# A change to a kernel

A Trainium2 kernel in raw Bass. Each change is traced through the code before it is run; then its result is given, and at the end why.

## The inputs

From the reference program:

~~~python
D_MODEL = 2048
BATCH = 1
SEQ = 256
DEPTH = 1
PLE_DIM = 256
MIX_WIDTH = D_MODEL
HG_KEY = 128
HG_VAL = 128
HG_WIDTH = MIX_WIDTH // 2
HG_HEADS = HG_WIDTH // HG_KEY
ATT_HEAD_DIM = 128
ATT_WIDTH = MIX_WIDTH - HG_WIDTH
ATT_HEADS = ATT_WIDTH // ATT_HEAD_DIM
DILATED_BRANCHES = ((128, 1), (512, 4), (2048, 16))
ATT_BLOCK = 128
CHUNK = 64
D_FF = 5632
CONV_WIDTH = 3
EPS = 1e-6
IN_SIZES = (HG_WIDTH, HG_WIDTH, HG_WIDTH, HG_WIDTH, ATT_WIDTH, ATT_WIDTH, ATT_WIDTH)
IN_COLS = sum(IN_SIZES)
MEM_LEN = 256
HEAD_DIM = 128
N_CONV_GROUPS = 4
CONV_W = N_CONV_GROUPS * HEAD_DIM
CONV_K = 31
N_FOX_HEADS = 8
FOX_W = N_FOX_HEADS * HEAD_DIM
N_MEM_HEADS = 4
MEM_W = N_MEM_HEADS * HEAD_DIM
MIX_W = CONV_W + FOX_W + MEM_W
Q_BLOCK = 128
FORGET_BIAS_INIT = 2.0
D_IN = 3 * CONV_W + 4 * FOX_W + N_FOX_HEADS + 2 * MEM_W
_drawn_inputs = setup_inputs
def setup_inputs(seed=0):
    out = dict(first_inputs(seed))
    for name, value in second_inputs(seed + 1).items():
        if name != "x":
            out[name + "_2"] = value
    return out
def setup_inputs(seed=0):
    import zlib
    import numpy as np
    out = dict(_drawn_inputs(seed))
    spreads = {}
    factors = {'conv_b': 3.489,
     'mem_2': 3.391,
     'norm_g_2': 4.972,
     'mem_norm_g_2': 8.0,
     'b_f_2': 64.0,
     'conv_b_2': 39.043,
     'conv_ln_g_2': 42.152,
     'conv_ln_b_2': 171.871,
     'w_mem_kv_2': 3.228}
    for name, (base, spread) in spreads.items():
        noise = np.random.default_rng([zlib.crc32(name.encode()), seed]).standard_normal(out[name].shape)
        drawn = base * np.exp(spread * noise) if base else spread * noise
        out[name] = __import__('jax').numpy.asarray(drawn.astype(out[name].dtype))
    for name, factor in factors.items():
        out[name] = (out[name] * factor).astype(out[name].dtype)
    return out
~~~

## The kernel

This version passes the check below. Parts that the changes do not touch are left out, as marked.

~~~python
from contextlib import ExitStack
import numpy as np
import concourse.bass as bass
from concourse import mybir
F32 = mybir.dt.float32
F32R = mybir.dt.float32r
BF16 = mybir.dt.bfloat16
U8 = mybir.dt.uint8
ALU = mybir.AluOpType
ACT = mybir.ActivationFunctionType
AX_X = mybir.AxisListType.X
P = 128
T = 256
D = 2048
KT = D // P
HEADS = 8
MEM_HEADS = 4
GROUPS = 4
TAPS = 31
# ... lines 20 to 27 left out
PARTS = 3
FOX_ROWS = 2 * PARTS * HEADS
QUARTERS = 4
# ... lines 31 to 40 left out
G_FOX, U_FOX = 258, 208
# ... lines 42 to 46 left out
V = {}
# ... lines 48 to 53 left out
        V[name] = at
        at += n
    return at
N_VEC = _vector_columns()
class Chain:
    def __init__(self, eng, sem):
        self.eng, self.sem, self.base, self.j = eng, sem, 0, 0
    def link(self, ins):
        self.j += 1
        ins.then_inc(self.sem, 1)
        self.eng.wait_ge(self.sem, self.base + self.j)
    def enter(self, i, per):
        self.start, self.per = self.base + self.j, per
        self.base, self.j = self.start + i * per, 0
    def leave(self, n):
        assert self.j == self.per, f"{self.sem}: {self.j} steps in the loop's body, {self.per} stated"
        self.base, self.j = self.start + n * self.per, 0
def build(nc, a, out):
    with ExitStack() as ctx:
        def sem(name):
            return ctx.enter_context(nc.semaphore(name))
# ... lines 75 to 88 left out
        vec = sb("vec", [P, N_VEC])
        ident = sb("ident", [P, P])
        ones = sb("ones", [P, P])
        bfox = sb("bfox", [FOX_ROWS, 1])
# ... lines 93 to 95 left out
        rstd = sb("rstd", [P, T])
        acc = sb("acc", [P, T])
        cols = sb("cols", [P, 32])
# ... lines 99 to 101 left out
        mult = sb("mult", [P, 3 * P], BF16)
# ... lines 103 to 108 left out
        act_a = sb("act_a", [P, KT, 2 * T], F32R)
# ... lines 110 to 173 left out
        upad = work2("upad", [P, GROUPS, TAPS - 1 + T])
        uc = work2("uc", [P, GROUPS, T])
        usq = work2("usq", [P, GROUPS, T])
# ... lines 177 to 181 left out
        sg_c = work2("sg_c", [P, GROUPS, T])
# ... lines 183 to 185 left out
        fgx = work2("fgx", [P, T])
        fge = work2("fge", [P, T])
        fvtok = work2("fvtok", [P, 2, P])
        fs = work2("fs", [P, 4 * P])
        fpT = work2("fpT", [P, 4 * P])
        fo = work2("fo", [P, T])
        zf = work2("zf", [FOX_ROWS, T])
        z1 = work2("z1", [FOX_ROWS, T])
        z2 = work2("z2", [FOX_ROWS, T])
        one8 = work2("one8", [FOX_ROWS, T])
        fox_rows = work2("fox_rows", [FOX_ROWS, 2 * HEADS + 2 + PARTS])
        cc = work2("cc", [FOX_ROWS, T])
        cpos = work2("cpos", [FOX_ROWS, T // 2])[:, :].bitcast(BF16)
        cneg = work2("cneg", [FOX_ROWS, T // 2])[:, :].bitcast(BF16)
        cpart = [work2(f"cpart{n}", [FOX_ROWS, T // 2])[:, :].bitcast(BF16) for n in range(2)]
# ... lines 201 to 206 left out
        ps_lev = ctx.enter_context(nc.psum_tensor("ps_lev", [P, 2, 2, T], F32))
        ps_sc = ctx.enter_context(nc.psum_tensor("ps_sc", [P, 2 * T], F32))
        ps_t = ctx.enter_context(nc.psum_tensor("ps_t", [P, 2 * T], F32))
# ... lines 210 to 214 left out
        def s(name):
            if name not in S:
                S[name] = sem(name)
            return S[name]
# ... lines 219 to 235 left out
        def step(name, n):
            kind, before = steps[name]
# ... lines 238 to 242 left out
        def wait(eng, name, n):
            if not (isinstance(n, int) and n == 0):
                eng.wait_ge(s(name), n)
        def output_made(eng, g, o, last, before):
            eng.wait_ge(*((w_used, g + 1) if o == last else (part_made, before + o + 1)))
# ... lines 248 to 263 left out
        def column(name, i, n=1):
            return vec[:, bass.ds(V[name] + i, n)]
        @block.sync
        def _(sp):
# ... lines 268 to 279 left out
            def constant(dst, name, done="consts_in"):
                full = tuple(slice(None) for _ in dst.shape)
                sp.dma_start(dst[full], a[name]).then_inc(s(done), 16)
            sp.dma_start(vec[:, 0:KT], a["vec"][:, 0:KT]).then_inc(s("vec_in"), 16)
# ... lines 284 to 290 left out
            sp.dma_start(vec[:, KT:], a["vec"][:, KT:]).then_inc(s("consts_in"), 16)
# ... lines 292 to 303 left out
            for c in range(2 * QUARTERS):
                load(G_OUT + NS + c, a["w_a"][G_OUT + NS + c], (G_OUT + NS + c) % NS)
                dst, src, done = (mem_again, "memT", "mem_back") if c < QUARTERS else (h, "xT", "x_back")
                q = quarter(c % QUARTERS)
                sp.dma_start(dst[:, q, :], a[src][:, q, :]).then_inc(s(done), 16)
# ... lines 309 to 317 left out
            sp.dma_start(fox_rows[:, :], a["fox_rows"]).then_inc(s("fox_in"), 16)
# ... lines 319 to 324 left out
        def _(act):
            chain = Chain(act, scalar_step)
            link = chain.link
            def hi(start, i, per, j, cells=KT):
                slot = (start + j) % NS
                act.wait_ge(w_landed[slot], i * (16 * per // NS) + 16 * ((start + j) // NS + 1))
                act.activation(whi[:, slot, 0:cells * P], stage[:, slot, 0:cells * P], ACT.Copy).then_inc(w_hi, 1)
            def evac(u, b, ahead=0):
                act.wait_ge(w_used, u + ahead + 1)
                act.wait_ge(out_free, u + 1)
                act.activation(small[:, b, :], ps[:, b, T:2 * T], ACT.Copy).then_inc(small_ready, 1)
            def inverse_root(t, waits, done):
                act.wait_ge(*waits)
                link(act.activation(t, t, ACT.Ln))
                act.activation(t, t, ACT.Exp, scale=-0.5).then_inc(done, 1)
            def norm(t, name):
                inverse_root(t, event(name + "_ms"), event(name + "_norm")[0])
            def split_hi(dst, src, done, scale=1.0):
                act.activation(dst, src, ACT.Copy, scale=scale).then_inc(step(done, 0)[0] if done in steps else s(done), 1)
            act.wait_ge(out_free, 2)
            act.activation(dummy[:, 1:2], dummy[:, 0:1], ACT.Copy)
            def hi_quarter(g, c):
                part = cells_of(c)
                act.activation(whi[:, g, part], stage[:, g, part], ACT.Copy).then_inc(first_done("hi", c), 1)
# ... lines 349 to 368 left out
            def attention_turned(n):
                wait(act, "p_turned", n + 1)
                act.activation(pT[:, :], ps_t[:, 0:3 * P], ACT.Copy).then_inc(s("pT_ready"), 1)
            def attention_out(n):
                wait(act, "att_out", n + 1)
                act.activation(xs_mix[:, bass.ds(HEADS + n, 1), 0:T], ps_b.unsqueeze(1), ACT.Copy).then_inc(s("att_hi"), 1)
            def recurrence_out(n):
                wait(act, "o_done", n + 1)
                act.activation(xs_mix[:, bass.ds(n, 1), 0:T], osb[:, :].unsqueeze(1), ACT.Copy).then_inc(s("o_hi"), 1)
            def mixers_head(i, before=None, memory=True):
# ... lines 379 to 385 left out
                act.activation(ef[:, :], hfx[:, :], ACT.Exp, scale=-1.0).then_inc(s("hf_exp"), 1)
# ... lines 387 to 391 left out
                act.activation(eq[:, :], hqx[:, :], ACT.Exp, scale=-1.0).then_inc(s("hq_exp"), 1)
# ... lines 393 to 407 left out
                act.activation(vtok[:, :, :], ps_t[:, 0:T].rearrange("p (a b) -> p a b", a=2), ACT.Copy).then_inc(s("vtok_ready"), 1)
# ... lines 409 to 415 left out
                act.activation(sT[:, P:2 * P], ps_cross, ACT.Copy).then_inc(s("cross_ready"), 1)
                wait(act, "att_max", i + 1)
                act.activation(sm[:, 0:P], sm[:, 0:P], ACT.Exp, bias=cols[:, 2:3]).then_inc(s("att_exp"), 1)
                act.activation(sm[:, P:3 * P], sm[:, P:3 * P], ACT.Exp, bias=cols[:, 3:4]).then_inc(s("att_exp"), 1)
# ... lines 420 to 426 left out
                act.activation(avtok[:, :, :], ps_t[:, 0:T].rearrange("p (a b) -> p a b", a=2), ACT.Copy).then_inc(s("avtok_ready"), 1)
                wait(act, "hg_lin", i + 1)
                act.activation(eg[:, :], hgx[:, :], ACT.Exp, scale=-1.0).then_inc(s("hg_exp"), 1)
# ... lines 430 to 472 left out
            def first_tap(block, b):
                w = [vec[:, bass.ds(V["conv"] + 4 * block + c, 1)] for c in (2, 3)]
                act.wait_ge(s("up_ready"), block + 1)
                act.activation(cy[:, b, :], upb[:, b, 2:T + 2], ACT.Identity, scale=w[0], bias=w[1])\
                   .then_inc(s("tap_made"), 1)
            def split_gated(pair):
                act.wait_ge(s("gv_done"), pair + 1)
                act.activation(big[:, bass.ds(pair, 1), 0:T], cy[:, 1:2, :], ACT.Copy).then_inc(s("xs_g_hi"), 1)
            def mlp_pairs(i, first=False, last=False):
                for q in range(2):
                    u = U_UP + 4 * i + 2 * q
                    pair = 2 * i + q
# ... lines 485 to 499 left out
                    act.wait_ge(s("gate_conv"), pair + 1)
# ... lines 501 to 507 left out
            def down_pair(i, last=False):
                for j in range(8):
                    if j % 4 == 3:
                        act.wait_ge(w_used, G_DOWN + 8 * i + j + 1)
                        act.wait_ge(out_free, U_DOWN + 2 * i + j // 4 + 1)
                        act.activation(small[:, j // 4, :], ps[:, j // 4, T:2 * T], ACT.Copy).then_inc(small_ready, 1)
# ... lines 514 to 522 left out
            def keep(outputs):
                for o in outputs:
                    output_made(act, G_PE + o // 8, o % 8, 7, o // 8 * 7)
                    act.activation(pe_out[:, o, :], whole_outputs[o % 4], ACT.Copy).then_inc(s("pe_kept"), 1)
            def split_h2(c):
                act.wait_ge(*step("h2_ready", c) if c else (s("h2_first"), 1))
                act.activation(xs_h[:, quarter(c), 0:T], h[:, quarter(c), :], ACT.Copy).then_inc(s("xs_h_hi"), 1)
# ... lines 530 to 541 left out
            act.activation(dummy[:, 0:1], rstd[:, 0:1], ACT.Sigmoid)
            def split_h3(k):
                act.wait_ge(s("h3_ready"), k + 1)
                act.activation(act_a[:, bass.ds(k, 1), 0:T], h[:, bass.ds(k, 1), :], ACT.Copy,
                               scale=column("norm_g_2", k)).then_inc(s("xs_n_hi"), 1)
# ... lines 547 to 556 left out
            with act.Fori(0, 3) as n:
# ... lines 558 to 560 left out
            for n in range(GROUPS):
# ... lines 562 to 565 left out
                if n == 0:
                    norm(rstd[:, :], "h3")
                else:
                    hi(G_CONV, 0, 0, 2 * n + 4)
                act.wait_ge(s("cv_lin"), n + 1)
                act.activation(ce[:, :], cx[:, 1, :], ACT.Sigmoid).then_inc(s("cv_sig"), 1)
                if n == 0:
                    hi(G_CONV, 0, 0, 4)
            act.wait_ge(s("z_abs"), 1)
            act.activation(z1[:, :], z1[:, :], ACT.Exp, scale=-1.0).then_inc(s("z_exp"), 1)
            act.wait_ge(s("z_exp"), 1)
            act.activation(z1[:, :], z1[:, :], ACT.Ln, bias=1.0).then_inc(s("z_ln"), 1)
            def fox_turned(n):
                wait(act, "fp_turned", n + 1)
                act.activation(fpT[:, 0:3 * P], ps_t[:, 0:3 * P], ACT.Copy).then_inc(s("fpT_ready"), 1)
# ... lines 581 to 607 stand in the diff
            def memory_turned(n):
                act.wait_ge(s("mp_turned"), n + 1)
                act.activation(fpT[:, :], ps_t[:, :], ACT.Copy).then_inc(s("mpT_ready"), 1)
            def memory_out(n):
                act.wait_ge(s("mo_done"), n + 1)
                act.activation(xs_y[:, GROUPS + HEADS + n, 0:T], fo[:, :], ACT.Copy).then_inc(s("mo_hi"), 1)
            for n in range(MEM_HEADS):
                u = U_MEM + 2 * n
                evac(u, 0, G_PG - U_PG)
                hi(G_MEM, 0, 0, 2 * n + 3)
                memory_turned(n - 1) if n else fox_turned(HEADS - 1)
                if n == 2:
                    norm(mu[:, :], "uc")
                evac(u + 1, 1, G_PG - U_PG)
# ... lines 622 to 624 left out
                for t in range(2):
                    act.activation(fs[:, t * T:t * T + T], ps_sc[:, t * T:t * T + T], ACT.Exp, bias=cols[:, 20 + t:21 + t],
                                   accum_out=cols[:, 22 + t:23 + t]).then_inc(s("mem_exp"), 1)
                act.wait_ge(s("mg_lin"), n + 1)
                act.activation(fge[:, :], fgx[:, :], ACT.Exp, scale=-1.0).then_inc(s("mg_exp"), 1)
                act.wait_ge(s("mv_turned"), n + 1)
                act.activation(fvtok[:, :, :], ps_b.rearrange("p (a b) -> p a b", a=2), ACT.Copy).then_inc(s("mvtok_ready"), 1)
            act.wait_ge(s("cl_ready"), GROUPS)
            act.activation(usq[:, :, :], uc[:, :, :], ACT.Sigmoid).then_inc(s("cl_sig"), 1)
            for k in range(GROUPS):
                evac(U_CG + k, k % 2, G_CG - U_CG)
                hi(G_CG, 0, 0, k + 3)
                if k == 0:
                    memory_turned(MEM_HEADS - 1)
                    act.wait_ge(s("cs_ready"), 1)
                    act.activation(xs_cv[:, :, 0:T], uc[:, :, :], ACT.Copy).then_inc(s("xs_cv_hi"), 1)
# ... lines 641 to 643 left out
                act.activation(usq[:, k, :], sg_c[:, k, :], ACT.Sigmoid).then_inc(s("cg_sig"), 1)
            for k in range(GROUPS):
                act.wait_ge(s("yc_ready"), k + 1)
                split_hi(xs_y[:, k, 0:T], usq[:, k, :], "xs_yc_hi")
            hi(G_PW, 0, 0, 3)
            with act.Fori(0, 3) as i:
# ... lines 650 to 660 left out
        def _(dve):
            chain = Chain(dve, vector_step)
            link = chain.link
            def lo(start, i, per, j, cells=KT):
                dve.wait_ge(w_hi, i * per + (start + j + 1))
                slot = (start + j) % NS
                part = slice(0, cells * P)
                dve.tensor_tensor(wlo[:, slot, part], stage[:, slot, part], whi[:, slot, part].bitcast(F32),
                                  ALU.subtract).then_inc(w_lo, 1)
            def add(u, b, dst=None):
                dve.wait_ge(small_ready, u + 1)
                dve.tensor_tensor(tmp[:, b, :] if dst is None else dst, ps[:, b, 0:T], small[:, b, :],
                                  ALU.add).then_inc(out_free, 1)
            def scaled(u, b, dst, done, by=None, factor=None):
                dve.wait_ge(out_free, u + 3)
                by = rstd[:, :] if by is None else by
                if factor is None:
                    dve.tensor_tensor(dst, tmp[:, b, :], by, ALU.mult).then_inc(s(done), 1)
                else:
                    dve.scalar_tensor_tensor(out=dst, in0=tmp[:, b, :], scalar=factor, in1=by,
                                             op0=ALU.mult, op1=ALU.mult).then_inc(s(done), 1)
            def logistic(e, exp_done, n):
                dve.wait_ge(s(exp_done), n)
                link(dve.tensor_scalar(e, e, LARGE, 1.0, ALU.min, ALU.add))
                link(dve.reciprocal(e, e))
# ... lines 686 to 688 left out
            def lo_quarter(g, c):
                part = cells_of(c)
                dve.wait_ge(*first_count("hi", g, c))
                dve.tensor_tensor(wlo[:, g, part], stage[:, g, part], whi[:, g, part].bitcast(F32),
                                  ALU.subtract).then_inc(first_done("lo", c), 1)
# ... lines 694 to 719 left out
            def mem_lo(half):
                for k in range(half * KT // 2, (half + 1) * KT // 2):
                    dve.wait_ge(*step("xs_mem_hi", k + 1))
                    dve.scalar_tensor_tensor(out=xs_mem[:, k, T:2 * T], in0=mem_raw[:, k, :],
                                             scalar=column("mem_norm_g_2", k), in1=xs_mem[:, k, 0:T].bitcast(F32),
                                             op0=ALU.mult, op1=ALU.subtract).then_inc(s("xs_mem"), 1)
# ... lines 726 to 731 left out
            def attention_split(n):
                wait(dve, "att_hi", n + 1)
                dve.tensor_tensor(xs_mix[:, bass.ds(HEADS + n, 1), T:2 * T], ps_b.unsqueeze(1),
                                  xs_mix[:, bass.ds(HEADS + n, 1), 0:T].bitcast(F32), ALU.subtract).then_inc(s("att_split"), 1)
# ... lines 736 to 738 left out
            def recurrence_split(n):
                wait(dve, "o_hi", n + 1)
                dve.tensor_tensor(xs_mix[:, bass.ds(n, 1), T:2 * T], osb[:, :].unsqueeze(1),
                                  xs_mix[:, bass.ds(n, 1), 0:T].bitcast(F32), ALU.subtract).then_inc(s("mix_done"), 1)
            diag = sT[:, :].rearrange("p (c t) -> p c t", c=3)[:, 0:3:2, :]
            def place_levels(i, levels):
                for n in levels:
# ... lines 746 to 749 left out
                    mask, made = lmask[:, n, :].rearrange("p (c t) -> p c t", c=2), ps_lev[:, n // 2 % 2, n % 2, :]
                    if n == 0:
                        dst, made = diag, made.rearrange("p (c t) -> p c t", c=2)
                    else:
                        m = 2 ** (n - 1)
                        dst, mask = odd(diag, m), odd(mask, m)
                        made = made[:, 0:P].rearrange("p (c b m) -> p c b m", c=2, m=m)
                    dve.copy_predicated(dst, mask, made).then_inc(s("lev_used"), 1)
            def mixers_head(i, before=None, memory=True):
# ... lines 759 to 815 left out
                dve.tensor_scalar(cols[:, 2:4], cols[:, 0:2], -1.0, None, ALU.mult).then_inc(s("att_max"), 1)
# ... lines 817 to 828 left out
                dve.tensor_scalar(sm[:, 0:P], sm[:, 0:P], cols[:, 6:7], None, ALU.mult).then_inc(s("p_ready"), 1)
                dve.tensor_scalar(sm[:, P:3 * P], sm[:, P:3 * P], cols[:, 7:8], None, ALU.mult).then_inc(s("p_ready"), 1)
# ... lines 831 to 862 left out
            def add_first(t, scaled, done):
                dve.wait_ge(*step(scaled, 1))
# ... lines 865 to 887 left out
            def conv(block, b, done):
                w = [vec[:, bass.ds(V["conv"] + 4 * block + c, 1)] for c in range(2)]
                dve.wait_ge(s("tap_made"), block + 1)
# ... lines 891 to 894 left out
            def gate(pair):
                conv(2 * pair + 1, 1, "val_conv")
                dve.wait_ge(s("gelu_done"), pair + 1)
                dve.wait_ge(s("val_conv"), pair + 1)
                dve.tensor_tensor(cy[:, 1, :], cy[:, 1, :], gl[:, :], ALU.mult).then_inc(s("gv_done"), 1)
            def split_gated(pair):
                dve.wait_ge(s("xs_g_hi"), pair + 1)
                dve.tensor_tensor(big[:, bass.ds(pair, 1), T:2 * T], cy[:, 1:2, :],
                                  big[:, bass.ds(pair, 1), 0:T].bitcast(F32), ALU.subtract).then_inc(s("xs_g"), 1)
            def mlp_pairs(i, first=False, last=False):
                for q in range(2):
                    u = U_UP + 4 * i + 2 * q
                    pair = 2 * i + q
# ... lines 908 to 940 left out
            for k in range(2):
                dve.wait_ge(s("xs_p_hi"), k + 1)
                dve.tensor_tensor(xs_p[:, k, T:2 * T], p_raw[:, k, :], xs_p[:, k, 0:T].bitcast(F32),
                                  ALU.subtract).then_inc(s("xs_p"), 1)
            down_pair(KT // 2 - 1, last=True)
            def split_h2(c):
                dve.wait_ge(s("xs_h_hi"), c + 1)
                dve.tensor_tensor(xs_h[:, quarter(c), T:2 * T], h[:, quarter(c), :],
                                  xs_h[:, quarter(c), 0:T].bitcast(F32), ALU.subtract).then_inc(s("xs_h"), 1)
# ... lines 950 to 966 left out
            def gated(k, b):
                dve.wait_ge(s("pg_sig"), k + 1)
                link(dve.tensor_tensor(pg_s[:, b:b + 1, :], pg_s[:, b:b + 1, :], pe_out[:, bass.ds(k, 1), :], ALU.mult))
                dve.tensor_tensor(h[:, bass.ds(k, 1), :], h[:, bass.ds(k, 1), :], pg_s[:, b:b + 1, :], ALU.add)\
                   .then_inc(s("h3_ready"), 1)
            def split_h3(k):
                dve.wait_ge(s("xs_n_hi"), k + 1)
                dve.scalar_tensor_tensor(out=act_a[:, bass.ds(k, 1), T:2 * T], in0=h[:, bass.ds(k, 1), :],
                                         scalar=column("norm_g_2", k), in1=act_a[:, bass.ds(k, 1), 0:T].bitcast(F32),
                                         op0=ALU.mult, op1=ALU.subtract).then_inc(s("xs_n"), 1)
            def gate_blocks(i, first=False):
                for j in range(4):
                    k = 4 * i + j
                    add(U_PG + k, j % 2, dst=pg_x[:, j % 2, :])
# ... lines 981 to 986 left out
            with dve.Fori(0, 3) as n:
                chain.enter(n, 4)
                gate_blocks(n + 1)
                chain.leave(3)
            gated(KT - 1, 1)
            split_h3(KT - 1)
            link(dve.memset(upad[:, :, :], 0.0))
            link(dve.memset(one8[:, :], 1.0))
            for n in range(GROUPS):
                u = U_CONV + 2 * n
                add(u, 0)
                if n == 0:
                    dve.wait_ge(*event("h3_summed"))
                    mean_square(ps_b, rstd[:, :], "h3_ms")
                    lo(G_CONV, 0, 0, 3)
                    add(u + 1, 1)
                    dve.wait_ge(s("fox_in"), 3 * 16)
                    dve.tensor_tensor(wfg[:, :, :], wfg[:, :, :],
                                      column("norm_g_2", 0, KT).unsqueeze(2).to_broadcast([P, KT, FOX_ROWS]), ALU.mult).then_inc(s("wfg_ready"), 1)
                    dve.wait_ge(*event("h3_norm"))
                    scaled(u, 0, cx[:, 0, :], "ca_lin")
                    scaled(u + 1, 1, cx[:, 1, :], "cv_lin")
                    lo(G_CONV, 0, 0, 4)
                else:
                    lo(G_CONV, 0, 0, 2 * n + 3)
                    scaled(u, 0, cx[:, 0, :], "ca_lin")
                    add(u + 1, 1)
                    lo(G_CONV, 0, 0, 2 * n + 4)
                    scaled(u + 1, 1, cx[:, 1, :], "cv_lin")
# ... lines 1016 to 1038 stand in the diff
            def fox_split(n):
                wait(dve, "fo_hi", n + 1)
                dve.tensor_tensor(xs_y[:, bass.ds(GROUPS + n, 1), T:2 * T], fo[:, :].unsqueeze(1),
                                  xs_y[:, bass.ds(GROUPS + n, 1), 0:T].bitcast(F32), ALU.subtract).then_inc(s("fo_split"), 1)
            def fox_head(i, before=None):
                u = U_FOX + 4 * i
                add(u, 0)
# ... lines 1046 to 1051 stand in the diff
                add(u + 1, 1)
                lo(G_FOX, i, 4, 4)
                scaled(u + 1, 1, fkT[:, :], "fk2_ready")
                add(u + 2, 0)
                lo(G_FOX, i, 4, 5)
# ... lines 1057 to 1079 stand in the diff
                fox_head(n + 1, n)
                chain.leave(HEADS - 1)
            uc_mean = ps_lev[:, 0, 0, :]
            uc_square = ps_lev[:, 1, 0, :]
            by_mean = mu[:, :].unsqueeze(1).to_broadcast([P, GROUPS, T])
            def memory_gated(n):
                dve.wait_ge(s("mo_ready"), n + 1)
                dve.tensor_tensor(fo[:, :], ps_a, fge[:, :], ALU.mult).then_inc(s("mo_done"), 1)
            def memory_split(n):
                dve.wait_ge(s("mo_hi"), n + 1)
                dve.tensor_tensor(xs_y[:, GROUPS + HEADS + n, T:2 * T], fo[:, :],
                                  xs_y[:, GROUPS + HEADS + n, 0:T].bitcast(F32), ALU.subtract).then_inc(s("mo_split"), 1)
            for n in range(MEM_HEADS):
                u = U_MEM + 2 * n
                if n == 2:
                    dve.wait_ge(*event("usq_summed"))
                    dve.tensor_scalar(mu[:, :], uc_square, 1.0 / (GROUPS * P), EPS, ALU.mult, ALU.add).then_inc(event("uc_ms")[0], 1)
                add(u, 0)
                scaled(u, 0, fqT[:, :], "mq_ready", factor=SCALE)
                lo(G_MEM, 0, 0, 2 * n + 3)
                if n == 3:
                    dve.wait_ge(*event("uc_norm"))
                    link(dve.tensor_tensor(uc[:, :, :], uc[:, :, :], by_mean, ALU.mult))
                    for k in range(GROUPS):
                        dve.tensor_scalar(uc[:, k, :], uc[:, k, :], column("conv_ln_g", k), column("conv_ln_b", k),
# ... lines 1105 to 1108 left out
                link(dve.tensor_reduce(cols[:, 18:20], ps_sc[:, :].rearrange("p (c t) -> p c t", c=2), AX_X, ALU.max))
                dve.tensor_scalar(cols[:, 20:22], cols[:, 18:20], -1.0, None, ALU.mult).then_inc(s("mem_max"), 1)
                scaled(u + 1, 1, fgx[:, :], "mg_lin")
                lo(G_MEM, 0, 0, 2 * n + 4)
                memory_split(n - 1) if n else fox_split(HEADS - 1)
                dve.wait_ge(s("mem_exp"), 2 * n + 2)
                link(dve.reciprocal(cols[:, 24:26], cols[:, 22:24]))
                for t in range(2):
                    dve.tensor_scalar(fs[:, t * T:t * T + T], fs[:, t * T:t * T + T], cols[:, 24 + t:25 + t], None,
                                      ALU.mult).then_inc(s("mp_ready"), 1)
                logistic(fge[:, :], "mg_exp", n + 1)
                link(dve.tensor_tensor(fge[:, :], fge[:, :], fgx[:, :], ALU.mult))
                if n == 0:
                    dve.wait_ge(*event("uc_summed"))
                    link(dve.tensor_scalar(mu[:, :], uc_mean, 1.0 / (GROUPS * P), None, ALU.mult))
                    link(dve.tensor_tensor(uc[:, :, :], uc[:, :, :], by_mean, ALU.subtract))
                    dve.tensor_tensor(usq[:, :, :], uc[:, :, :], uc[:, :, :], ALU.mult).then_inc(s("usq_ready"), 1)
            dve.wait_ge(s("cl_sig"), 1)
            dve.tensor_tensor(uc[:, :, :], uc[:, :, :], usq[:, :, :], ALU.mult).then_inc(s("cs_ready"), 1)
            for k in range(GROUPS):
# ... lines 1129 to 1131 left out
                if k == 1:
                    memory_gated(MEM_HEADS - 1)
                    dve.wait_ge(s("xs_cv_hi"), 1)
                    dve.tensor_tensor(xs_cv[:, :, T:2 * T], uc[:, :, :], xs_cv[:, :, 0:T].bitcast(F32),
                                      ALU.subtract).then_inc(s("xs_cv"), 1)
# ... lines 1137 to 1140 left out
            for k in range(GROUPS + 1):
                if k < GROUPS:
                    output_made(dve, G_PW, k, GROUPS - 1, 14)
                    dve.tensor_tensor(usq[:, k, :], whole_outputs[k], sg_c[:, k, :], ALU.mult).then_inc(s("yc_ready"), 1)
                if k:
                    dve.wait_ge(s("xs_yc_hi"), k)
                    dve.tensor_tensor(xs_y[:, k - 1, T:2 * T], usq[:, k - 1, :], xs_y[:, k - 1, 0:T].bitcast(F32),
                                      ALU.subtract).then_inc(s("xs_yc"), 1)
# ... lines 1149 to 1170 left out
        def _(pool):
            chain = Chain(pool, pool_step)
            link = chain.link
            def halve(t, n, dst, done):
# ... lines 1175 to 1177 left out
                pool.tensor_tensor(dst, t[:, 0, :], t[:, 1, :], ALU.add).then_inc(event(done)[0], 1)
# ... lines 1179 to 1209 left out
            def squares_and_gain(count, tile, sq, ready, done, gain):
                link(pool.memset(acc[:, :], 0.0))
                total = acc[:, :].unsqueeze(1)
                with pool.Fori(0, count) as i:
                    chain.enter(i, 1)
# ... lines 1215 to 1217 left out
                    if gain is not None:
                        g = column(gain, i).unsqueeze(2).to_broadcast([P, 1, T])
                        pool.tensor_tensor(tile(i), tile(i), g, ALU.mult).then_inc(step(done + "_gain", 0)[0], 1)
                    pool.wait_ge(*step(done + "_acc", i + 1))
                    chain.leave(count)
# ... lines 1223 to 1225 left out
            squares_and_gain(KT, lambda i: mixed[:, bass.ds(i, 1), :], sq1[:, :].unsqueeze(1),
                             lambda i: pool.wait_ge(out_free, U_OUT + i + 3), "mixed", "ln_mix_post")
            def residual(t, name):
                by_norm = rstd[:, :].unsqueeze(1).to_broadcast([P, KT // QUARTERS, T])
# ... lines 1230 to 1245 left out
            def token_norm(i):
                for q in range(4):
                    n = 4 * i + q
                    pool.wait_ge(out_free, U_UP + n + 3)
                    wait(pool, "gate_conv" if q % 2 == 0 else "val_conv", 2 * i + q // 2)
                    pool.tensor_tensor(upb[:, q % 2, 2:T + 2], tmp[:, q % 2, :], rstd[:, :], ALU.mult).then_inc(s("up_ready"), 1)
            token_norm(0)
            pool.wait_ge(*event("mem_norm"))
            pool.tensor_tensor(mkv[:, :, :], mkv[:, :, :], rstd_mem[:, :].unsqueeze(1).to_broadcast([P, HEADS, T]),
                               ALU.mult).then_inc(s("mkv_ready"), 1)
            with pool.Fori(0, FT // 2 - 1) as n:
                token_norm(n + 1)
            squares_and_gain(KT, lambda i: y[:, bass.ds(i, 1), :], sq2[:, :].unsqueeze(1),
                             lambda i: pool.wait_ge(out_free, U_DOWN + i + 3), "y", "ln_ffn_post")
            pool.wait_ge(*event("y_norm"))
# ... lines 1261 to 1285 stand in the diff
            link(pool.tensor_tensor(usq[:, 0:2, :], usq[:, 0:2, :], usq[:, 2:4, :], ALU.add))
            pool.tensor_tensor(usq[:, 0, :], usq[:, 0, :], usq[:, 1, :], ALU.add).then_inc(event("usq_sum")[0], 1)
            pool.wait_ge(*event("h3_ms"))
            squares_and_gain(KT - 1, lambda i: h4[:, bass.ds(i, 1), :], sq4[:, 0:1, :],
                             lambda i: pool.wait_ge(s("h4_ready"), i + 1), "h4", "final_g")
            pool.wait_ge(s("h4_last_sq"), 1)
            link(pool.tensor_tensor(h4[:, KT - 1, :], h4[:, KT - 1, :],
                                    column("final_g", KT - 1).to_broadcast([P, T]), ALU.mult))
            pool.wait_ge(*step("h4_gain", KT - 1))
            pool.wait_ge(*event("h4_norm"))
            by_norm = rstd[:, :].unsqueeze(1).to_broadcast([P, KT // QUARTERS, T])
            last = quarter(QUARTERS - 1)
            pool.tensor_tensor(o_out[:, last, :], h4[:, last, :], by_norm, ALU.mult).then_inc(s("o_last"), 1)
        @block.tensor
        def _(pe):
# ... lines 1301 to 1304 left out
            def cells(slot, bank, xs, order, opens=True, closes=True, ready=None):
                for n, c in enumerate(order):
                    if ready is not None:
# ... lines 1308 to 1313 left out
            def whole(start, i, per, j, u, bank, xs, order=tuple(range(KT)), ready=None):
                await_block(start, i, per, j, u)
                cells((start + j) % NS, bank, xs, order, ready=ready).then_inc(w_used, 1)
            def column_sums(dst, srcs, waits, done):
                for n, src in enumerate(srcs):
                    pe.wait_ge(*waits(n))
                    ins = pe.matmul(dst, ones[:, :], src, start=n == 0, stop=n == len(srcs) - 1)
                ins.then_inc(event(done)[0], 1)
            def turn(dst, src, done, inc=1):
                ins = pe.transpose(dst, src, ident[:, :])
                if inc:
                    ins.then_inc(s(done), 1)
            def masked_scores(q, k, terms):
                for t, (c0, c1) in enumerate(((0, P), (P, 3 * P))):
                    rows, n = slice(t * P, t * P + P), c1 - c0
                    for m, (l, r) in enumerate(terms(rows, n)):
# ... lines 1330 to 1332 left out
            def weighted(dst, v, pt):
# ... lines 1334 to 1365 left out
            def mixers_head(i, before=None, memory=True):
# ... lines 1367 to 1369 left out
                def first_whole(g, u, b):
# ... lines 1371 to 1376 left out
                    cells(g, b, act_a, range(KT), ready=ready).then_inc(w_used, 1)
# ... lines 1378 to 1385 left out
                else:
# ... lines 1387 to 1390 left out
                    cells(2, b, act_a, range(KT // 2, KT), opens=False).then_inc(w_used, 1)
# ... lines 1392 to 1410 left out
                if first:
# ... lines 1412 to 1414 left out
                    cells((start + 6) % NS, b, act_a, range(3 * KT // 4, KT), opens=False).then_inc(w_used, 1)
# ... lines 1416 to 1433 left out
            half = len(early) // 2
# ... lines 1435 to 1458 left out
            for j in range(2):
                whole(G_UP, 0, 0, j, U_UP + j, j % 2, act_a, ready=None if j else lambda c: pe.wait_ge(s("xs_u"), c + 1))
# ... lines 1461 to 1463 left out
            cells((G_UP + 2) % NS, 0, act_a, range(KT // 2, KT), opens=False).then_inc(w_used, 1)
# ... lines 1465 to 1480 left out
            def parts(g, outs, last, per, xs, kept=None):
                pe.wait_ge(w_lo, g + 1)
                for o in outs:
                    if kept is not None and kept + o >= len(whole_outputs):
                        pe.wait_ge(s("pe_kept"), kept + o - len(whole_outputs) + 1)
                    place = whole_outputs[o % len(whole_outputs)]
                    for c in range(per):
                        cell = slice((o * per + c) * P, (o * per + c + 1) * P)
# ... lines 1489 to 1498 left out
            for j in range(4):
                whole(G_PG, 0, 0, j, U_PG + j, j % 2, xs_h,
                      ready=None if j else lambda c: pe.wait_ge(s("xs_h"), c * QUARTERS // KT + 1))
            with pe.Fori(0, 3) as i:
                for j in range(4):
                    whole(G_PG + 4, i, 4, j, U_PG + 4 + 4 * i + j, j % 2, xs_h)
            late = KT - 2
            for j in range(2):
                await_block(G_CONV, 0, 0, j, U_CONV + j)
                cells((G_CONV + j) % NS, j, act_a, range(late), closes=False,
                      ready=None if j else lambda c: pe.wait_ge(s("xs_n"), c + 1))
            for j in range(2):
                cells((G_CONV + j) % NS, j, act_a, range(late, KT), opens=False,
                      ready=None if j else lambda c: pe.wait_ge(s("xs_n"), c + 1)).then_inc(w_used, 1)
            column_sums(ps_b, [acc[:, :]], lambda n: step("h3_acc", KT), "h3_summed")
            for j in range(2, 2 * GROUPS):
                whole(G_CONV, 0, 0, j, U_CONV + j, j % 2, act_a)
            pe.wait_ge(s("wfg_ready"), 1)
            for k in range(KT):
                ins = pe.matmul(ps_t[0:FOX_ROWS, 0:T], wfg[:, k, :], h[:, k, :], start=k == 0, stop=k == KT - 1)
            ins.then_inc(s("fl_ready"), 1)
            def fox_turned(n):
                wait(pe, "fp_ready", 2 * n + 2)
                for c in range(3):
                    turn(ps_t[:, c * P:(c + 1) * P], fs[:, c * P:(c + 1) * P], "fp_turned", c == 2)
            def fox_out(n):
                wait(pe, "fvtok_ready", n + 1)
                wait(pe, "fpT_ready", n + 1)
                weighted(ps_a, fvtok, fpT).then_inc(s("fo_ready"), 1)
# ... lines 1528 to 1546 stand in the diff
            fox_head(0)
            with pe.Fori(0, HEADS - 1) as n:
                fox_head(n + 1, n)
            def memory_turned(n):
                pe.wait_ge(s("mp_ready"), 2 * n + 2)
                for t in range(2):
                    for m in range(2):
                        turn(ps_t[:, m * T + t * P:m * T + t * P + P], fs[:, t * T + m * P:t * T + m * P + P],
                             "mp_turned", t and m)
            def memory_out(n):
                pe.wait_ge(s("mvtok_ready"), n + 1)
                pe.wait_ge(s("mpT_ready"), n + 1)
                wait(pe, "mo_done", n)
                pe.matmul(ps_a, fvtok[:, 0, :], fpT[:, 0:T], start=True, stop=False)
                pe.matmul(ps_a, fvtok[:, 1, :], fpT[:, T:2 * T], start=False, stop=True).then_inc(s("mo_ready"), 1)
            column_sums(ps_lev[:, 0, 0, :], [sg_c[:, 2, :]], lambda n: event("uc_sum"), "uc_summed")
            pe.wait_ge(s("mkv_ready"), 1)
            for n in range(MEM_HEADS):
                u = U_MEM + 2 * n
                whole(G_MEM, 0, 0, 2 * n, u, 0, act_a)
                memory_turned(n - 1) if n else fox_turned(HEADS - 1)
                whole(G_MEM, 0, 0, 2 * n + 1, u + 1, 1, act_a)
# ... lines 1569 to 1575 left out
                if n == 1:
                    column_sums(ps_lev[:, 1, 0, :], [usq[:, 0, :]], lambda n: event("usq_sum"), "usq_summed")
            for k in range(GROUPS):
                whole(G_CG, 0, 0, k, U_CG + k, k % 2, act_a)
# ... lines 1580 to 1584 left out
            parts(G_PW, range(GROUPS), GROUPS - 1, GROUPS, xs_cv)
            pe.wait_ge(s("fo_split"), HEADS)
            pe.wait_ge(s("mo_split"), MEM_HEADS)
            order = tuple(range(GROUPS, KT)) + tuple(range(GROUPS))
            with pe.Fori(0, 4) as i:
                for j in range(4):
                    whole(G_OUT2, i, 4, j, U_OUT2 + 4 * i + j, j % 2, xs_y, order,
                          ready=None if j else lambda c: c == 0 and pe.wait_ge(s("xs_yc"), GROUPS))
            column_sums(ps_a, [acc[:, :], sq4[:, 1, :]],
                        lambda n: (s("h4_last_sq"), 1) if n else step("h4_acc", KT - 1), "h4_summed")
def kernel(**inputs):
# ... lines 1596 to 1626 left out
    bfox = np.tile(get["b_f_2"].reshape(HEADS), 2 * PARTS).reshape(FOX_ROWS, 1)
    fox_rows = np.zeros((2, PARTS, HEADS, 2 * HEADS + 2 + PARTS), f32)
# ... lines 1629 to 1632 left out
    fox_rows = fox_rows.reshape(FOX_ROWS, -1)
    cw = np.stack([vector(x) for x in (*get["conv_w"][0], get["conv_b"][0])], axis=2)
    cw = np.stack([cw[:, :FT], cw[:, FT:]], axis=2).reshape(P, 8 * FT)
    taps = np.stack([vector(x) for x in get["conv_w_2"][0]], axis=2).reshape(P, GROUPS * TAPS)
    vec = np.concatenate([
# ... lines 1638 to 1669 left out
~~~

## The check

Each version is built for the chip and then run in the instruction-level simulator with its race detector on. The run must end, and the outputs must be finite and agree with the reference within bounds. A version can fail by a data race, a semaphore race, a deadlock, NaN or inf, wrong values, a read of memory that it has not written, or a refusal by the build. The simulator fills memory that was never written with NaN and refuses most reads of bytes that still belong to an earlier tile.

## Change 1, to the kernel above

~~~diff
--- before.py
+++ after.py
@@ -581,27 +581,53 @@
             def fox_out(n):
                 wait(act, "fo_done", n + 1)
                 act.activation(xs_y[:, bass.ds(GROUPS + n, 1), 0:T], fo[:, :].unsqueeze(1), ACT.Copy).then_inc(s("fo_hi"), 1)
+            def tap_column(tap, k):
+                return vec[:, bass.ds(V["taps"] + k * TAPS + tap, 1)]
+            def first_taps():
+                act.wait_ge(s("u_ready"), GROUPS)
+                for k in range(GROUPS):
+                    act.activation(uc[:, k, :], upad[:, k, 0:T], ACT.Identity, scale=tap_column(0, k),
+                                   bias=column("conv_b_2", k)).then_inc(s("tap_made"), 1)
+            def tap_products(i, j):
+                made = (sg_c, usq)[j % 2]
+                if not (isinstance(i, int) and j <= 2):
+                    act.wait_ge(s("tap_added"), i * 8 + 2 * (j - 2))
+                for k in range(GROUPS):
+                    act.activation(made[:, k:k + 1, :], upad[:, k:k + 1, bass.ds(4 * i + j, T)], ACT.Copy,
+                                   scale=tap_column(4 * i + j, k)).then_inc(s("tap_made"), 1)
             def fox_head(i, before=None):
                 u = U_FOX + 4 * i
                 evac(u, 0, G_PG - U_PG)
                 hi(G_FOX, i, 4, 3)
-                if before is not None:
-                    fox_turned(before)
+                if before is None:
+                    first_taps()
+                else:
+                    tap_products(before, 3)
                 evac(u + 1, 1, G_PG - U_PG)
                 hi(G_FOX, i, 4, 4)
+                if before is None:
+                    tap_products(0, 1)
+                else:
+                    fox_turned(before)
+                    tap_products(before, 4)
                 evac(u + 2, 0, G_PG - U_PG)
                 hi(G_FOX, i, 4, 5)
-                if before is not None:
+                if before is None:
+                    tap_products(0, 2)
+                else:
                     fox_out(before)
-                wait(act, "fox_max", i + 1)
-                act.activation(fs[:, 0:P], fs[:, 0:P], ACT.Exp, bias=cols[:, 10:11], accum_out=cols[:, 12:13]).then_inc(s("fox_exp"), 1)
-                act.activation(fs[:, P:3 * P], fs[:, P:3 * P], ACT.Exp, bias=cols[:, 11:12], accum_out=cols[:, 13:14]).then_inc(s("fox_exp"), 1)
+                    tap_products(before, 5)
                 evac(u + 3, 1, G_PG - U_PG)
                 hi(G_FOX, i, 4, 6)
                 wait(act, "fg_lin", i + 1)
                 act.activation(fge[:, :], fgx[:, :], ACT.Exp, scale=-1.0).then_inc(s("fg_exp"), 1)
                 wait(act, "fv_turned", i + 1)
                 act.activation(fvtok[:, :, :], ps_b.rearrange("p (a b) -> p a b", a=2), ACT.Copy).then_inc(s("fvtok_ready"), 1)
+                wait(act, "fox_max", i + 1)
+                act.activation(fs[:, 0:P], fs[:, 0:P], ACT.Exp, bias=cols[:, 10:11], accum_out=cols[:, 12:13]).then_inc(s("fox_exp"), 1)
+                act.activation(fs[:, P:3 * P], fs[:, P:3 * P], ACT.Exp, bias=cols[:, 11:12], accum_out=cols[:, 13:14]).then_inc(s("fox_exp"), 1)
+                if before is not None:
+                    tap_products(before, 6)
             fox_head(0)
             with act.Fori(0, HEADS - 1) as n:
                 fox_head(n + 1, n)
@@ -1016,23 +1042,24 @@
                 dve.wait_ge(s("cv_sig"), n + 1)
                 dve.wait_ge(s("ca_lin"), n + 1)
                 dve.tensor_tensor(upad[:, n, TAPS - 1:], cx[:, 0, :], ce[:, :], ALU.mult).then_inc(s("u_ready"), 1)
-            dve.wait_ge(s("fl_ready"), 1)
-            link(dve.tensor_tensor(zf[:, :], ps_t[0:FOX_ROWS, 0:T], rstd[0:FOX_ROWS, :], ALU.mult))
-            link(dve.tensor_scalar(zf[:, :], zf[:, :], bfox[:, 0:1], None, ALU.add))
-            link(dve.tensor_scalar(z1[:, :], zf[:, :], -1.0, None, ALU.mult))
-            dve.tensor_tensor(z1[:, :], zf[:, :], z1[:, :], ALU.max).then_inc(s("z_abs"), 1)
-            link(dve.tensor_scalar(zf[:, :], zf[:, :], 0.0, None, ALU.min))
-            dve.wait_ge(s("z_ln"), 1)
-            link(dve.tensor_tensor(z2[:, :], zf[:, :], z1[:, :], ALU.subtract))
-            link(dve.tensor_tensor_scan(cc[:, :], one8[:, :], z2[:, :], 0.0, ALU.mult, ALU.add))
-            for n, (whole_c, left) in enumerate(((cc, z1), (z1, z2))):
-                link(dve.tensor_copy(cpart[n], whole_c[:, :]))
-                link(dve.tensor_tensor(left[:, :], whole_c[:, :], cpart[n], ALU.subtract))
-            keeps = [fox_rows[:, 2 * HEADS + 2 + n:2 * HEADS + 3 + n] for n in range(PARTS)]
-            link(dve.tensor_scalar(cc[:, :], z2[:, :], keeps[2], None, ALU.mult))
-            for n in range(2):
-                link(dve.scalar_tensor_tensor(out=cc[:, :], in0=cpart[n], scalar=keeps[n], in1=cc[:, :],
-                                              op0=ALU.mult, op1=ALU.add))
+            def forget_gate():
+                dve.wait_ge(s("fl_ready"), 1)
+                link(dve.tensor_tensor(zf[:, :], ps_t[0:FOX_ROWS, 0:T], rstd[0:FOX_ROWS, :], ALU.mult))
+                link(dve.tensor_scalar(zf[:, :], zf[:, :], bfox[:, 0:1], None, ALU.add))
+                link(dve.tensor_scalar(z1[:, :], zf[:, :], -1.0, None, ALU.mult))
+                dve.tensor_tensor(z1[:, :], zf[:, :], z1[:, :], ALU.max).then_inc(s("z_abs"), 1)
+                link(dve.tensor_scalar(zf[:, :], zf[:, :], 0.0, None, ALU.min))
+                dve.wait_ge(s("z_ln"), 1)
+                link(dve.tensor_tensor(z2[:, :], zf[:, :], z1[:, :], ALU.subtract))
+                link(dve.tensor_tensor_scan(cc[:, :], one8[:, :], z2[:, :], 0.0, ALU.mult, ALU.add))
+                for n, (whole_c, left) in enumerate(((cc, z1), (z1, z2))):
+                    link(dve.tensor_copy(cpart[n], whole_c[:, :]))
+                    link(dve.tensor_tensor(left[:, :], whole_c[:, :], cpart[n], ALU.subtract))
+                keeps = [fox_rows[:, 2 * HEADS + 2 + n:2 * HEADS + 3 + n] for n in range(PARTS)]
+                link(dve.tensor_scalar(cc[:, :], z2[:, :], keeps[2], None, ALU.mult))
+                for n in range(2):
+                    link(dve.scalar_tensor_tensor(out=cc[:, :], in0=cpart[n], scalar=keeps[n], in1=cc[:, :],
+                                                  op0=ALU.mult, op1=ALU.add))
             def fox_gated(n):
                 wait(dve, "fo_ready", n + 1)
                 dve.tensor_tensor(fo[:, :], ps_a, fge[:, :], ALU.mult).then_inc(s("fo_done"), 1)
@@ -1046,6 +1073,8 @@
                 lo(G_FOX, i, 4, 3)
                 wait(dve, "fsc_ready", i)
                 scaled(u, 0, fqT[:, :], "fq_ready", factor=SCALE)
+                if before is None:
+                    forget_gate()
                 for n, t in enumerate((cpos, cneg)):
                     dve.tensor_scalar(t, cc[:, :], fox_rows[:, bass.ds(i + n * HEADS, 1)],
                                       fox_rows[:, 2 * HEADS + n:2 * HEADS + n + 1], ALU.mult, ALU.add).then_inc(s("c_ready"), 1)
@@ -1057,23 +1086,23 @@
                 scaled(u + 2, 0, fvT[:, :], "fv_ready")
                 if before is not None:
                     fox_gated(before)
+                add(u + 3, 1)
+                lo(G_FOX, i, 4, 6)
+                if before is not None:
+                    fox_split(before)
+                scaled(u + 3, 1, fgx[:, :], "fg_lin")
                 wait(dve, "fsc_ready", i + 1)
                 wait(dve, "fp_turned", i)
                 link(dve.tensor_tensor(fs[:, 0:3 * P], ps_sc[:, 0:3 * P], bias_fox, ALU.add))
                 link(dve.tensor_reduce(cols[:, 8:9], fs[:, 0:P], AX_X, ALU.max))
                 link(dve.tensor_reduce(cols[:, 9:10], fs[:, P:3 * P], AX_X, ALU.max))
                 dve.tensor_scalar(cols[:, 10:12], cols[:, 8:10], -1.0, None, ALU.mult).then_inc(s("fox_max"), 1)
-                if before is not None:
-                    fox_split(before)
-                add(u + 3, 1)
+                logistic(fge[:, :], "fg_exp", i + 1)
+                link(dve.tensor_tensor(fge[:, :], fge[:, :], fgx[:, :], ALU.mult))
                 wait(dve, "fox_exp", 2 * i + 2)
                 link(dve.reciprocal(cols[:, 14:16], cols[:, 12:14]))
                 dve.tensor_scalar(fs[:, 0:P], fs[:, 0:P], cols[:, 14:15], None, ALU.mult).then_inc(s("fp_ready"), 1)
                 dve.tensor_scalar(fs[:, P:3 * P], fs[:, P:3 * P], cols[:, 15:16], None, ALU.mult).then_inc(s("fp_ready"), 1)
-                lo(G_FOX, i, 4, 6)
-                scaled(u + 3, 1, fgx[:, :], "fg_lin")
-                logistic(fge[:, :], "fg_exp", i + 1)
-                link(dve.tensor_tensor(fge[:, :], fge[:, :], fgx[:, :], ALU.mult))
             fox_head(0)
             with dve.Fori(0, HEADS - 1) as n:
                 chain.enter(n, 7)
@@ -1261,25 +1290,20 @@
             residual(y, "y")
             squares_and_gain(KT, lambda i: h[:, bass.ds(i, 1), :], sq3.unsqueeze(1),
                              lambda i: pool.wait_ge(s("h3_ready"), i + 1), "h3", None)
-            pool.wait_ge(s("u_ready"), GROUPS)
-            taps = vec[:, V["taps"]:V["taps"] + GROUPS * TAPS].rearrange("p (k t) -> p k t", k=GROUPS)
-            every = [P, GROUPS, T]
-            def tap_product(dst, tap):
-                return pool.tensor_tensor(dst, upad[:, :, bass.ds(tap, T)],
-                                          taps[:, :, bass.ds(tap, 1)].to_broadcast(every), ALU.mult)
-            tap_product(uc[:, :, :], 0).then_inc(s("tap_done"), 1)
-            pool.wait_ge(s("tap_done"), 1)
-            pool.tensor_tensor(uc[:, :, :], uc[:, :, :], column("conv_b_2", 0, GROUPS).unsqueeze(2).to_broadcast(every),
-                               ALU.add).then_inc(s("tap_done"), 1)
-            with pool.Fori(0, (TAPS - 1) // 2) as i:
-                chain.enter(i, 2)
-                for j, made in enumerate((usq, sg_c)):
-                    pool.wait_ge(s("tap_done"), 2 * i + j + 1)
-                    link(tap_product(made[:, :, :], 2 * i + j + 1))
-                    pool.wait_ge(s("tap_done"), 2 * i + j + 2)
-                    pool.tensor_tensor(uc[:, :, :], uc[:, :, :], made[:, :, :], ALU.add).then_inc(s("tap_done"), 1)
-                chain.leave((TAPS - 1) // 2)
-            pool.wait_ge(s("tap_done"), TAPS + 1)
+            def add_tap(i, j):
+                made = (sg_c, usq)[j % 2]
+                for half in range(2):
+                    pair = slice(2 * half, 2 * half + 2)
+                    pool.wait_ge(s("tap_made"), i * 16 + 4 * j + 2 * half + 2)
+                    if not (isinstance(i, int) and j == 1):
+                        pool.wait_ge(s("tap_added"), i * 8 + 2 * (j - 1) + half - 1)
+                    pool.tensor_tensor(uc[:, pair, :], uc[:, pair, :], made[:, pair, :], ALU.add).then_inc(s("tap_added"), 1)
+            add_tap(0, 1)
+            add_tap(0, 2)
+            with pool.Fori(0, HEADS - 1) as n:
+                for j in range(3, 7):
+                    add_tap(n, j)
+            pool.wait_ge(s("tap_added"), 2 * (TAPS - 1))
             link(pool.tensor_tensor(sg_c[:, 0:2, :], uc[:, 0:2, :], uc[:, 2:4, :], ALU.add))
             pool.tensor_tensor(sg_c[:, 2, :], sg_c[:, 0, :], sg_c[:, 1, :], ALU.add).then_inc(event("uc_sum")[0], 1)
             pool.wait_ge(s("usq_ready"), 1)
@@ -1528,19 +1552,19 @@
             def fox_head(i, before=None):
                 u = U_FOX + 4 * i
                 whole(G_FOX, i, 4, 0, u, 0, act_a)
+                whole(G_FOX, i, 4, 1, u + 1, 1, act_a)
                 if before is not None:
                     fox_turned(before)
-                whole(G_FOX, i, 4, 1, u + 1, 1, act_a)
+                whole(G_FOX, i, 4, 2, u + 2, 0, act_a)
                 if before is not None:
                     fox_out(before)
-                whole(G_FOX, i, 4, 2, u + 2, 0, act_a)
+                whole(G_FOX, i, 4, 3, u + 3, 1, act_a)
                 wait(pe, "c_ready", 2 * i + 2)
                 wait(pe, "fq_ready", i + 1)
                 wait(pe, "fk2_ready", i + 1)
                 wait(pe, "fox_max", i)
                 masked_scores(fqT, fkT, lambda rows, n: ((cpos[:, rows], cneg[:, 0:n]),))\
                     .then_inc(s("fsc_ready"), 1)
-                whole(G_FOX, i, 4, 3, u + 3, 1, act_a)
                 wait(pe, "fv_ready", i + 1)
                 turn(ps_b[:, 0:P], fvT[:, 0:P], None, 0)
                 turn(ps_b[:, P:T], fvT[:, P:T], "fv_turned")
~~~

### Trace

1. The hunks in order.
   - ACT `fox_head`: new `first_taps` (writes `uc`) and `tap_products` (writes `sg_c`/`usq`), counting `tap_made` and waiting on `tap_added`. The `fs` exps move to the end.
   - DVE before the heads: the forget gate becomes the function `forget_gate()` (`zf`, `z1`, `z2`, `cc`, `cpart`; `fl_ready`, `z_abs`, `z_ln`).
   - DVE `fox_head`: calls `forget_gate()` after the first `scaled` of head 0.
   - DVE tail of the head: `add(u + 3)`, `lo 6`, `fg_lin` and the logistic are moved earlier.
   - Pool: tap products removed, `add_tap` added on `tap_made`/`tap_added`.
   - PE `fox_head`: `whole` 1, 2 and 3 are issued earlier.

2. Tap arithmetic. `first_taps` makes 4 increments, each `tap_products` 4. Taps 1 and 2 come in head 0, taps 3 to 6 of index `n` in heads 1 to 7: 2 + 28 = 30 = TAPS - 1. From a zero count, `add_tap(0, 1)` half 0 waits 6: 4 first taps plus k = 0, 1 of tap 1. The last, n = 6, j = 6, half 1, waits 96 + 24 + 2 + 2 = 124 = 4 + 120. The numbers are exact if the semaphore starts at zero.

3. Reuse of the product buffers. Tap 3 overwrites `sg_c` after `tap_added` >= 2, which is both halves of tap 1. Middle case n = 3, j = 4: it waits 24 + 4 = 28, so 14 taps are added, and tap 16 overwrites `usq`, last holding tap 14. On Pool, `i * 8 + 2 * (j - 1) + half - 1` for tap 2 half 0 is 1 and half 1 is 2: the same pair's previous add. These counts hold.

4. Does `tap_made` start at zero? The name already exists: the MLP's `first_tap` does `.then_inc(s("tap_made"), 1)` and DVE's `conv` waits `s("tap_made"), block + 1`. `s(name)` returns one semaphore per name. With D_FF = 5632 there are 44 column blocks for each of gate and value, so 88 blocks and a count of 88 at the end of the MLP. No printed line clears it.

5. Following that: Pool's `wait_ge(s("tap_made"), 6)` is already met, as are all waits up to 88. After the h3 squares, Pool can add `sg_c` into `uc` before `first_taps` has run. The removed block's `pool.wait_ge(s("u_ready"), GROUPS)` no longer holds Pool; ACT's `u_ready` wait does not order Pool either. This is a real fault: the add is not ordered with ACT's writes. Whether it is reported depends on ACT reaching those writes, and on what earlier data lie at those `work2` addresses; that layout is left out.

6. Forget gate order. ACT, before `fox_head(0)`, still issues `act.wait_ge(s("z_abs"), 1)`, then the Exp, then the Ln that counts `z_ln`. No hunk touches those lines. Formerly DVE ran the gate before its own `fox_head(0)`. Now DVE reaches it only after `add(u, 0)`, `lo(G_FOX, i, 4, 3)` and `scaled(u, 0, ...)`. Can DVE get through these while ACT stands at `z_abs`?

7. `add(u, 0)` with u = U_FOX = 208 waits `small_ready` >= 209. The 209th increment is `evac(208, 0)`: `evac` counts one per unit, and the convolution phase's last unit is U_CONV + 7, one below U_FOX, since its eight units precede the heads. In ACT's `fox_head`, `evac(u, 0, G_PG - U_PG)` stands after the `z_abs` wait in the same program. ScalarE's queue is strict FIFO by the Trainium skill's PSUM page, and a wait in its stream holds what follows.

8. Circle for the first trip: ACT waits for `z_abs` = 1, whose printed increment is in `forget_gate()`; DVE waits for `small_ready` 209, which ACT makes only afterwards. Even past the add, `lo(..., 3)` would need `hi(G_FOX, 0, 4, 3)` from ACT's same later section.

9. Could another increment break the circle? A `small_ready` count already at 209 would have let the previous version's `add` read `small` before its evacuation, so the index matches the unit exactly. `z_abs` appears nowhere else in print. PE is no help: `fl_ready` is counted from `wfg_ready` and `h`, and it fills the first heads' blocks, but neither clears the circle. It then halts on its own waits.

10. Remaining moves.
    - `fge`: ACT rewrites it after `fg_lin`, which DVE issues after `fox_gated(before)`; ACT's `fox_out(before)` waits `fo_done` too.
    - `fgx`: it is rewritten after the linked product of the previous head.
    - `ps_t`: the zf read ends long before `fox_turned(0)` in head 1, because `c_ready` of head 0 depends on the gate.
    - PE's `whole` 3 ahead of the scores uses bank 1, freed by `add(u + 1)`, which waits on nothing from the scores of that head.
    - ACT now takes `fox_max` after `fg_exp` and `fvtok_ready`; DVE issues `fg_lin` before `fox_max`, and PE issues the fv transposes after the scores. These close without a circle.
    - Operands: ACT `activation` with a [P, 1] scale from `vec` is an allowed pointer operand; Pool's add stays in SBUF.

11. Weighing. Two faults stand. The `tap_made` reuse lets Pool run ahead, and depends on what a checker says of adding stale `uc`; ACT's own writes to `uc` never come, since ACT never passes `z_abs`. The circle between `z_abs` and `small_ready` holds on every schedule, in head 0. A hang is forecast, with a data race or unwritten read from the reused `tap_made` as the alternative.

Verdict before the run: it deadlocks (chance of passing: 2 in 100).

### Result

The version read memory that it had not written, or went out of bounds.

~~~text
RuntimeError: Attempt to read data for sbuf tensor uc_110 (id: 67) accessed memory that's potentially conflicting with
  - pe_out_106 (line 82, 
~~~

## Trying a fix

Step 5 found it: Pool's first `add_tap` reads `uc_110` while its bytes still conflict with `pe_out_106`, the MLP's `tap_made` increments having met count 6; the message is cut there. Pool's waits need those 88 added. Step 8's circle also needs ACT's `z_abs` block after `hi(G_FOX, 0, 4, 3)`.

~~~diff
--- before.py
+++ after.py
@@ -572,8 +572,9 @@
                 if n == 0:
                     hi(G_CONV, 0, 0, 4)
-            act.wait_ge(s("z_abs"), 1)
-            act.activation(z1[:, :], z1[:, :], ACT.Exp, scale=-1.0).then_inc(s("z_exp"), 1)
-            act.wait_ge(s("z_exp"), 1)
-            act.activation(z1[:, :], z1[:, :], ACT.Ln, bias=1.0).then_inc(s("z_ln"), 1)
+            def forget_gate():
+                act.wait_ge(s("z_abs"), 1)
+                act.activation(z1[:, :], z1[:, :], ACT.Exp, scale=-1.0).then_inc(s("z_exp"), 1)
+                act.wait_ge(s("z_exp"), 1)
+                act.activation(z1[:, :], z1[:, :], ACT.Ln, bias=1.0).then_inc(s("z_ln"), 1)
             def fox_turned(n):
                 wait(act, "fp_turned", n + 1)
@@ -601,4 +602,5 @@
                 hi(G_FOX, i, 4, 3)
                 if before is None:
+                    forget_gate()
                     first_taps()
                 else:
@@ -1295,5 +1297,5 @@
                 for half in range(2):
                     pair = slice(2 * half, 2 * half + 2)
-                    pool.wait_ge(s("tap_made"), i * 16 + 4 * j + 2 * half + 2)
+                    pool.wait_ge(s("tap_made"), 2 * FT + i * 16 + 4 * j + 2 * half + 2)
                     if not (isinstance(i, int) and j == 1):
                         pool.wait_ge(s("tap_added"), i * 8 + 2 * (j - 1) + half - 1)
~~~

With `2 * FT` = 88 added, the first half of tap 1 waits 94, so `first_taps` and both products precede the add. The last wait is 212. ACT now makes `small_ready` 209 and the `hi` that DVE needs before it waits for `z_abs`, so the circle opens. The risk is an increment of `tap_made` in a left-out line, or a race in the reordered heads that the first failure hid. Chance of passing: 82 in 100.

The patched version passed the check.

The run confirms that the three hunks together pass the check; the patched version was not run on a chip. The first two move ACT's forget-gate lines and the third raises Pool's waits. No run tested the move or the raised waits alone, so neither is proven by itself. The calls of `first_tap` stand in left-out lines, so the count of 88 rests on the block numbers and on this run: with fewer increments Pool's last wait for 212 could not be met. The patch cures the early read and gives up no part of the change: products stay on ACT and `forget_gate()` stays in DVE's head 0. `2 * FT` ties Pool's waits to the MLP's number of `tap_made` increments, so they must change together.

## Why change 1 failed

The rule that decides the case is the code's: `s(name)` returns one semaphore per name, so a count begins where earlier users left it. Before the change, Pool wrote `uc` itself behind its `u_ready` wait, and `tap_done` ordered each later add. A chip is harmed too: by the code, Pool would sum stale bytes, whatever a checker says. For the circle, the rule is that a wait holds what follows it in its engine's stream; DVE formerly made `z_abs` before it needed ACT's first evacuation of `fox_head(0)`.

The trace in hindsight. Step 3 swapped the two product buffers: `(sg_c, usq)[j % 2]` gives `usq` for odd `j`, so tap 3 overwrites `usq` and tap 16 overwrites `sg_c`; its counts are not affected. Steps 4 and 5 found the cause, though Pool's first add takes `usq`, not `sg_c` as step 5 says. Step 5 then went wrong in saying that the outcome "depends on ACT reaching those writes". A read before the first write fails without those writes ever coming. Nor was the `work2` layout needed: no printed line writes `uc` before `first_taps`, so the read meets NaN or another tile's bytes either way.

Step 11 ranked the circle first because it "holds on every schedule". The read holds on every schedule too. After the h3 squares nothing unmet holds Pool's first adds, while a hang shows only when all progress has stopped.

The circle between `z_abs` and `small_ready` in steps 6 to 8 follows from the printed lines, though no run shows it alone. The patched version moves ACT's wait behind the evacuation and the `hi` that DVE needs, and it ran to its end.

To carry over. When a change adds waits on a named semaphore, search for that name's earlier increments, and when it moves a buffer's first write to another engine, check what now holds the first reader. Rank a premature read above a hang if the reader neither stands in the circle nor waits on anything behind it.
